# A change to a kernel

A Trainium2 kernel in Tile. Each change is traced through the code before it is run; then its result is given, and at the end why.

## The inputs

From the reference program:

~~~python
D_MODEL = 1024
BATCH = 1
SEQ = 512
DEPTH = 2
CHUNK = 64
Q_BLOCK = 128
ROPE_THETA = 10000.0
EPS = 1e-6
D_FF = 2816
N_BRANCH = 4
MIX_WIDTH = 512
DA_HEADS = 4
DA_QK_DIM = 64
DA_V_DIM = 128
GLA_HEADS = 4
GLA_DK = 64
GLA_DV = 128
GLA_GATE_RANK = 16
GLA_GATE_TAU = 16.0
SSD_HEADS = 8
SSD_HEAD_DIM = 64
SSD_GROUPS = 2
SSD_STATE = 128
SSD_CONV = 4
SSD_INNER = SSD_HEADS * SSD_HEAD_DIM
SSD_CONV_DIM = SSD_INNER + 2 * SSD_GROUPS * SSD_STATE
RW_HEADS = 8
RW_HEAD = 64
RW_DIM = RW_HEADS * RW_HEAD
RW_DECAY_RANK = 64
RW_A_RANK = 64
RW_GATE_RANK = 128
RW_DECAY_SCALE = 0.606531
RW_GN_EPS = 64e-5
DA_SIZES = (DA_HEADS * 2 * DA_QK_DIM, DA_HEADS * 2 * DA_QK_DIM, DA_HEADS * DA_V_DIM)
GLA_SIZES = (GLA_HEADS * GLA_DK, GLA_HEADS * GLA_DK, GLA_HEADS * GLA_DV, GLA_HEADS * GLA_DV, GLA_GATE_RANK)
SSD_SIZES = (SSD_INNER, SSD_CONV_DIM, SSD_HEADS)
RW_SIZES = (RW_DIM, RW_DIM, RW_DIM, RW_DECAY_RANK, RW_A_RANK, RW_GATE_RANK)
GATE_COLS = N_BRANCH * D_MODEL
~~~

The reference program's inputs, by name, type and shape:

~~~text
x: float32 [1, 512, 1024]
ffn1_norm: float32 [2, 1024]
ffn1_wg: float32 [2, 1024, 2816]
ffn1_wu: float32 [2, 1024, 2816]
ffn1_wd: float32 [2, 2816, 1024]
mix_norm: float32 [2, 1024]
w_in: float32 [2, 1024, 10520]
da_lambda_q1: float32 [2, 64]
da_lambda_k1: float32 [2, 64]
da_lambda_q2: float32 [2, 64]
da_lambda_k2: float32 [2, 64]
da_norm: float32 [2, 128]
gla_gate_w2: float32 [2, 16, 256]
gla_gate_b: float32 [2, 256]
gla_norm: float32 [2, 128]
ssd_conv_w: float32 [2, 4, 1024]
ssd_conv_b: float32 [2, 1024]
ssd_dt_bias: float32 [2, 8]
ssd_a_log: float32 [2, 8]
ssd_d: float32 [2, 8]
ssd_norm: float32 [2, 512]
rw_mu: float32 [2, 1792]
rw_w0: float32 [2, 512]
rw_w2: float32 [2, 64, 512]
rw_a0: float32 [2, 512]
rw_a2: float32 [2, 64, 512]
rw_g2: float32 [2, 128, 512]
rw_k_k: float32 [2, 512]
rw_k_a: float32 [2, 512]
rw_r_k: float32 [2, 512]
rw_norm_w: float32 [2, 512]
rw_norm_b: float32 [2, 512]
w_branch: float32 [2, 4, 512, 1024]
gate_b: float32 [2, 4, 1024]
w_out: float32 [2, 1024, 1024]
ffn2_norm: float32 [2, 1024]
ffn2_wg: float32 [2, 1024, 2816]
ffn2_wu: float32 [2, 1024, 2816]
ffn2_wd: float32 [2, 2816, 1024]
final_norm: float32 [1024]
~~~

## The kernel

This version passes the check below. Parts that the changes do not touch are left out, as marked.

~~~python
import math
from contextlib import ExitStack, contextmanager
from functools import partial
import numpy as np
import concourse.bass as bass
import concourse.tile as tile
from concourse import mybir
F32 = mybir.dt.float32
F32R = mybir.dt.float32r
I32 = mybir.dt.int32
AF = mybir.ActivationFunctionType
ALU = mybir.AluOpType
AX = mybir.AxisListType
PSUM = bass.MemoryType.PSUM
DRAM = bass.MemoryType.DRAM
L, S, D, F, NFT = 2, 512, 1024, 2816, 22
EPS = 1e-6
NG, NR = 19, 30
NORM_PRIO = 200
TAIL = 3
SLACK = (1.0, 2.0)
TAGS = (("os", "os", "rs", "rs"), ("oy", "oy", "pb", "pb"))
BANKS = {"pb": 2, "rs": 2, "os": 2, "oy": 2}
GN_EPS = 64e-5
DECAY = 0.606531
NT = 4
NC = 8
DA_Q, DA_K, DA_V = 0, 512, 1024
GLA_Q, GLA_K, GLA_V, GLA_OG, GLA_LR = 1536, 1792, 2048, 2560, 3072
SSD_Z, SSD_XBC, SSD_DT = 3088, 3600, 4624
RW_R, RW_K, RW_V, RW_WA, RW_G = 4632, 5144, 5656, 6168, 6296
GATES = 6424
FEAT = (
    [("rwa", RW_WA), ("rwg", RW_G)]
    + [(f"rw{n}{p}", o + 128 * p) for p in range(4) for n, o in (("r", RW_R), ("k", RW_K), ("v", RW_V))]
    + [("misc", None)]
    + [(f"gq{p}", GLA_Q + 128 * p) for p in range(2)]
    + [(f"gk{p}", GLA_K + 128 * p) for p in range(2)]
    + [(f"xbc{i}", SSD_XBC + 128 * i) for i in range(8)]
    + [(f"gate{i}", GATES + 128 * i) for i in range(32)]
)
FEAT_AT = {n: i for i, (n, _) in enumerate(FEAT)}
TOK = [("dq", DA_Q), ("dk", DA_K), ("dv", DA_V), ("gv", GLA_V), ("og", GLA_OG), ("z", SSD_Z)]
TOK_AT = {n: i for i, (n, _) in enumerate(TOK)}
PRM = {}
# ... lines 46 to 52 left out
NPRM = _n
ROW = {"dt_bias": (0, 8), "a_log": (8, 8), "ssd_d": (16, 8)}
NROW = 24
CST = {}
# ... lines 57 to 63 left out
NCST = _n
class Body:
    def __init__(self, tc, a, layers=L):
        self.tc, self.nc, self.a = tc, tc.nc, a
        self.layers = layers
    def tt(self, out, in0, in1, op, eng=None):
        return (eng or self.nc.vector).tensor_tensor(out=out, in0=in0, in1=in1, op=op)
    def mul(self, out, in0, in1, eng=None):
        return self.tt(out, in0, in1, ALU.mult, eng)
    def add(self, out, in0, in1, eng=None):
        return self.tt(out, in0, in1, ALU.add, eng)
    def sub(self, out, in0, in1, eng=None):
        return self.tt(out, in0, in1, ALU.subtract, eng)
    def ts(self, out, in0, s1, op0, s2=None, op1=None, eng=None):
        kw = {} if op1 is None else {"op1": op1}
        return (eng or self.nc.vector).tensor_scalar(out=out, in0=in0, scalar1=s1, scalar2=s2, op0=op0, **kw)
    def stt(self, out, in0, s, in1, op0, op1):
        return self.nc.vector.scalar_tensor_tensor(out=out, in0=in0, scalar=s, in1=in1, op0=op0, op1=op1)
    def act(self, out, in_, func, **kw):
        return self.nc.scalar.activation(out=out, in_=in_, func=func, **kw)
    def rsqrt(self, y, a, pool, tag):
        nc = self.nc
        shape = list(a.shape)
        t = pool.tile(shape, F32, tag=tag + "t", name=tag + "t")
# ... lines 88 to 93 left out
        for _ in range(3):
# ... lines 95 to 97 left out
    def rsqrt_neg_half(self, hm, pool):
        t = pool.tile([128, 1], F32, tag="nrt", bufs=4, name="nrt")
        y = pool.tile([128, 1], F32, tag="nry", bufs=4, name="nry")
        self.ts(t.bitcast(I32), hm.bitcast(I32), 1, ALU.logical_shift_right)
        self.ts(y.bitcast(I32), t.bitcast(I32), -1.0, ALU.mult, 1597463007.0 + 2.0**30 - 2.0**22, ALU.add)
        for _ in range(3):
            self.stt(t, y, hm[:, 0:1], y, ALU.mult, ALU.mult)
            self.stt(y, t, 1.5, y, ALU.add, ALU.mult)
        return y
    def keep(self, t):
        self.nc.gpsimd.memset(t, 1.0)
        self.nc.gpsimd.memset(t[:, 0:512:64], 0.0)
        return t
    @contextmanager
    def prio(self, d):
        self.tc.cur_priority += d
        yield
        self.tc.cur_priority -= d
    def chained(self, last, fn):
        if last is None:
            return fn()
        with self.tc.issue_after(last.ins):
            return fn()
    def unit(self, ap, lo="dve"):
        nc = self.nc
        raw = self.wp.tile([128, 1024], F32, tag="wraw", name="wraw")
        nc.sync.dma_start(out=raw, in_=ap)
        hi = self.wp.tile([128, 1024], F32R, tag="whi", name="whi")
        low = self.wp.tile([128, 1024], F32R, tag="wlo", name="wlo")
        nc.scalar.copy(hi, raw)
        eng = nc.gpsimd if lo == "pool" else nc.vector
        eng.tensor_tensor(out=low, in0=raw, in1=hi.bitcast(F32), op=ALU.subtract)
        return hi, low
    def mm3(self, ps, lh, ll, rh, rl, first, last):
        mm = self.nc.tensor.matmul
        mm(out=ps, lhsT=lh, rhs=rh, start=first, stop=False)
        mm(out=ps, lhsT=lh, rhs=rl, start=False, stop=False)
        return mm(out=ps, lhsT=ll, rhs=rh, start=False, stop=last)
    def feat(self, ap):
        hi, low = self.unit(ap)
        ps = self.small("pb")
        for k in range(8):
            c = slice(k * 128, (k + 1) * 128)
            self.mm3(ps, hi[:, c], low[:, c], self.xh[:, k, :], self.xl[:, k, :], k == 0, k == 7)
        return ps
    def feat2(self, aps):
        ws = [self.unit(ap, "pool") for ap in aps]
        pss = [self.small("pb") for _ in aps]
        last = None
        for h in range(2):
            n = slice(256 * h, 256 * h + 256)
            for (hi, low), ps in zip(ws, pss):
                for k in range(8):
                    c = slice(k * 128, (k + 1) * 128)
                    last = self.chained(last if k == 0 else None, lambda: self.mm3(
                        ps[:, n], hi[:, c], low[:, c], self.xh[:, k, n], self.xl[:, k, n], k == 0, k == 7))
        return pss
    def tok(self, units, lh, ll, tags=("pb", "pb", "oy", "oy"), tail=0):
        mm = self.nc.tensor.matmul
        pst = [self.small(t) for t in tags]
        nk = 2 * len(units)
        def one(t, k, hi, low):
            lt = slice(t * 128, (t + 1) * 128)
            c = slice((k % 2) * 512, (k % 2 + 1) * 512)
            mm(out=pst[t], lhsT=lh(k)[:, lt], rhs=hi[:, c], start=k == 0, stop=False)
            mm(out=pst[t], lhsT=lh(k)[:, lt], rhs=low[:, c], start=False, stop=False)
            mm(out=pst[t], lhsT=ll(k)[:, lt], rhs=hi[:, c], start=False, stop=k == nk - 1)
        n = len(units) - tail
        for u, ap in enumerate(units[:n]):
            w = self.unit(ap)
            for k in (2 * u, 2 * u + 1):
                for t in range(NT):
                    one(t, k, *w)
        ws = [self.unit(ap) for ap in units[n:]]
        for t in range(NT):
            for j, w in enumerate(ws):
                for k in (2 * (n + j), 2 * (n + j) + 1):
                    one(t, k, *w)
        return pst
    def small(self, name, shape=(128, 512)):
        return self.pp.tile(list(shape), F32, tag=name, bufs=BANKS[name], name=name)
    def gain_row(self, gain, pool):
        g = pool.tile([128, 1024], F32, tag="grow", bufs=1, name="grow")
        self.nc.sync.dma_start(out=g, in_=gain.partition_broadcast(128))
        return g
    def norm(self, *args, **kw):
        with self.prio(-NORM_PRIO):
            self.norm_(*args, **kw)
    def norm_(self, x, gain, pool, out=None, g=None):
        nc = self.nc
        if out is None:
            self.xh = self.xp.tile([128, 8, 512], F32R, tag="xh", name="xh")
            self.xl = self.xp.tile([128, 8, 512], F32R, tag="xl", name="xl")
        if g is None:
            g = self.gain_row(gain, pool)
        for t in range(NT):
            hm = [pool.tile([128, 1], F32, tag=f"hm{h}", bufs=4, name="hm") for h in range(2)]
            for h in range(2):
                junk = pool.tile([128, 512], F32, tag="junk", bufs=1, name="junk")
                ss = pool.tile([128, 1], F32, tag=f"ss{h}", bufs=4, name="ss")
                self.act(junk, x[t][h], AF.Square, accum_out=ss)
                self.ts(hm[h], ss, -0.5 / D, ALU.mult, hm[0][:, 0:1] if h else -0.5 * EPS, ALU.add)
            r = self.rsqrt_neg_half(hm[1], pool)
            xn = [pool.tile([128, 512], F32, tag="xn", bufs=6, name="xn") for _ in range(2)]
            for h in range(2):
# ... lines 203 to 209 left out
                o = (slice(None), slice(4 * h, 4 * h + 4), slice(t * 128, (t + 1) * 128))
                nc.scalar.copy(self.xh[o], ps)
                self.sub(self.xl[o], ps, self.xh[o].bitcast(F32))
    def store_x(self, x, dst):
        for t in range(NT):
            for h in range(2):
                self.nc.sync.dma_start(
                    out=dst[t * 128 : (t + 1) * 128, h * 512 : (h + 1) * 512], in_=x[t][h]
                )
    def load_x(self, src, pool, tag, tiles=range(NT)):
        x = []
        for t in tiles:
            row = []
            for h in range(2):
                v = pool.tile([128, 512], F32, tag=tag, bufs=8, name="x")
                self.nc.sync.dma_start(out=v, in_=src[t * 128 : (t + 1) * 128, h * 512 : (h + 1) * 512])
                row.append(v)
            x.append(row)
        return x
    def ffn(self, i, xsrc, xdst, gain, out=None):
        nc, tc, a = self.nc, self.tc, self.a
        with tc.tile_pool(name=f"ffn{i}", bufs=1, reuse_waits="tile") as fp:
            hh = fp.tile([128, NFT, 512], F32R, name="hh")
            hl = fp.tile([128, NFT, 512], F32R, name="hl")
            for f in range(NFT):
                if f == 0:
                    psg, psu = self.feat2([a["ffn_gu"][i, f, 0], a["ffn_gu"][i, f, 1]])
                else:
                    psg = self.feat(a["ffn_gu"][i, f, 0])
                    psu = self.feat(a["ffn_gu"][i, f, 1])
                s = fp.tile([128, 512], F32, tag="s", bufs=2, name="s")
                self.act(s, psg, AF.Silu)
                self.mul(s, s, psu)
                nc.scalar.copy(hh[:, f, :], s)
                self.sub(hl[:, f, :], s, hh[:, f, :].bitcast(F32))
            x = self.load_x(xsrc, fp, "x")
            for h in range(2):
                units = [a["ffn_d"][i, h, j] for j in range(11)]
                pst = self.tok(units, lambda k: hh[:, k, :], lambda k: hl[:, k, :], TAGS[h], tail=TAIL * h)
                for t in range(NT):
                    self.stt(x[t][h], pst[t], 0.5, x[t][h], ALU.mult, ALU.add)
            if xdst is not None:
                self.store_x(x, xdst)
            self.norm(x, gain, fp, out)
    def p(self, name, i=0, n=1):
        o = PRM[name][0] + i
        return self.prm[:, o : o + n]
    def c(self, name):
        o, w = CST[name]
        return self.cst[:, o : o + w]
    def row(self, name):
        o, w = ROW[name]
        return self.rows[:, o : o + w]
    def mix(self, l, xsrc, xdst, gain):
        nc, tc, a = self.nc, self.tc, self.a
        self.l = l
        self.wf = lambda n: a["win_f"][l, FEAT_AT[n]]
        self.wt = lambda n: [a["win_t"][l, TOK_AT[n], u] for u in range(4)]
        with tc.tile_pool(name=f"mc{l}", bufs=1, reuse_waits="tile") as cp:
            self.cp = cp
            self.cst = cp.tile([128, 1152], F32, name="cst")[:, 0:NCST]
            nc.sync.dma_start(out=self.cst, in_=a["cst"])
            self.prm = cp.tile([128, NPRM], F32, name="prm")
            nc.sync.dma_start(out=self.prm, in_=a["prm"][l])
            self.rows = cp.tile([128, 32], F32, name="rows")[:, 0:NROW]
            nc.sync.dma_start(out=self.rows, in_=a["rows"][l].partition_broadcast(128))
            self.lor = cp.tile([128, 1280], F32, name="lor")
            nc.sync.dma_start(out=self.lor, in_=a["lor"][l])
            self.gtbd, self.bones = (cp.tile([128, 128], F32R, name=n) for n in ("gtbd", "bones"))
            nc.scalar.copy(self.gtbd, self.c("gtbd"))
            nc.scalar.copy(self.bones, self.c("bones"))
            yd = self.dp.tile([4, 128, 4, 512], F32, tag="yd", name="yd")
            gd = self.dp.tile([32, 128, 512], F32, tag="gd", name="gd")
            self.acc, self.done = None, set()
            with ExitStack() as es:
                with tc.tile_pool(name=f"mg{l}", bufs=NG, side="right", reuse_waits="tile") as gp:
                    self.gp = gp
                    self.cotrace([self.first(yd[3]), self.others(yd)], self.filler(yd, gd, es))
                    gp.tile([128, 120], F32, bufs=1, name="fill")
                yp = es.enter_context(tc.tile_pool(name=f"my{l}", bufs=1, side="right", reuse_waits="tile"))
                x = self.load_x(xsrc, yp, "x")
                acc = []
                for _ in self.merge(2, self.yc, gd, yp, acc):
                    pass
                for h in range(2):
                    units = [a["wout"][l, h, u] for u in range(4)]
                    pst = self.tok(units, lambda k: acc[k // 4][0][:, k % 4, :], lambda k: acc[k // 4][1][:, k % 4, :],
                                   TAGS[h], tail=TAIL * h)
                    for t in range(NT):
                        self.add(x[t][h], pst[t], x[t][h])
                self.store_x(x, xdst)
                self.norm(x, gain, yp)
                yp.tile([128, 56], F32, name="fill")
                cp.tile([128, 24], F32, name="fill")
    def first(self, ydst):
        with self.tc.tile_pool(name=f"mr{self.l}", bufs=1, reuse_waits="tile") as rp:
            self.rp = rp
            yield from self.rwkv(ydst)
        self.done.add(3)
    def others(self, yd):
        yield from self.diff_attn(yd[0])
        self.done.add(0)
        yield from self.gla(yd[1])
        self.done.add(1)
        yield from self.ssd()
        self.done.add(2)
    def filler(self, yd, gd, es):
        order = (0, 3, 1, 2)
        ys = {}
        def load(m):
            if not ys:
                self.mp = es.enter_context(self.tc.tile_pool(name=f"mm{self.l}", bufs=1, reuse_waits="tile"))
            ys[m] = self.y_split()
            y = self.mp.tile([128, 4, 512], F32, tag="y", name="y")
            self.nc.sync.dma_start(out=y, in_=yd[m])
            for k in range(4):
                self.nc.scalar.copy(ys[m][0][:, k], y[:, k])
                self.sub(ys[m][1][:, k], y[:, k], ys[m][0][:, k].bitcast(F32))
        for m in order:
            for d in range(8):
                if not ys and {0, 3} <= self.done:
                    load(0)
                self.gate(gd, m * 8 + d)
                yield True
        for n, m in enumerate(order[:3]):
            while not {0, 3, m} <= self.done:
                yield False
            if m not in ys:
                load(m)
            for u, _ in enumerate(self.merge(m, ys[m], gd)):
                nxt = order[n + 1]
                if u == 0 and nxt in self.done and nxt != 2:
                    load(nxt)
                yield True
    def y_split(self):
        return [self.mp.tile([128, 4, 512], F32R, tag=t, bufs=2, name=t) for t in ("yh", "yl")]
    def gate(self, gd, i):
        ps = self.feat(self.wf(f"gate{i}"))
        sg = self.cp.tile([128, 512], F32, tag="sg", bufs=2, name="sg")
        self.act(sg, ps, AF.Sigmoid, bias=self.p("gate_b", i))
        self.nc.sync.dma_start(out=gd[i], in_=sg)
    def cotrace(self, streams, filler):
        pe = 0.0
        ready = [[0.0, i, s] for i, s in enumerate(streams)]
        while ready:
            ready.sort(key=lambda z: z[:2])
            cur = ready[0]
            if cur[0] > pe and next(filler, False):
                pe += 5.2
                continue
            cost = next(cur[2], None)
            if cost is None:
                ready.remove(cur)
                continue
            start = max(cur[0], pe) if cost[0] > 3 else cur[0]
            pe = max(pe, cur[0]) + cost[0]
            cur[0] = start + cost[0] + cost[1] * SLACK[cur[1]]
        for f in filler:
            assert f
    def g2(self, shape=(128, 512), dt=F32, name="g"):
        return self.gp.tile(list(shape), dt, tag="g", name=name)
    def merge(self, m, ys, gd, lp=None, outs=None):
        nc, a, mp = self.nc, self.a, self.mp
        yh, yl = ys
        first = self.acc is None
        if first:
            self.acc = []
        acc = self.acc
        for u in range(4):
            hi, low = self.unit(a["wbr"][self.l, m, u])
            pss = []
            if outs is not None and u == 0:
                pss = [self.small("pb") for _ in range(2)]
                last = None
                for n in (slice(0, 384), slice(384, 512)):
                    for d2, ps in enumerate(pss):
                        for k in range(4):
                            c = slice((d2 * 4 + k) * 128, (d2 * 4 + k + 1) * 128)
                            last = self.chained(last if k == 0 else None, lambda: self.mm3(
                                ps[:, n], hi[:, c], low[:, c], yh[:, k, n], yl[:, k, n], k == 0, k == 3))
            for d2 in range(2):
                d = 2 * u + d2
                sg = mp.tile([128, 512], F32, tag="msg", bufs=6, name="msg")
                nc.sync.dma_start(out=sg, in_=gd[m * 8 + d])
                ps = pss[d2] if pss else self.small("pb")
                for k in range(4) if not pss else ():
                    c = slice((d2 * 4 + k) * 128, (d2 * 4 + k + 1) * 128)
                    self.mm3(ps, hi[:, c], low[:, c], yh[:, k, :], yl[:, k, :], k == 0, k == 3)
                if first:
                    t = mp.tile([128, 512], F32, tag="acc", bufs=8, name="acc")
                    self.mul(t, sg, ps)
                    acc.append(t)
                    continue
                self.mul(sg, sg, ps)
                self.add(acc[d], acc[d], sg)
                if outs is not None:
                    if d % 4 == 0:
                        outs.append([lp.tile([128, 4, 512], F32R, name=n) for n in ("ah", "al")] if d else self.y_split())
                    nc.scalar.copy(outs[-1][0][:, d % 4, :], acc[d])
                    self.sub(outs[-1][1][:, d % 4, :], acc[d], outs[-1][0][:, d % 4, :].bitcast(F32))
            yield 5.2, 0
    def rwkv(self, ydst):
        nc, a, rp = self.nc, self.a, self.rp
        mm = nc.tensor.matmul
        def r2(shape=(128, 512), name="r"):
            return rp.tile(list(shape), F32, tag="r", bufs=NR, name=name)
        def sm(shape, tag, bufs=2):
            return rp.tile(list(shape), F32, tag=tag, bufs=bufs, name=tag)
        mu = self.p("mu", 0, 14)
        omu = rp.tile([128, 14], F32, name="omu")
# ... lines 420 to 423 left out
        def shifted(name, i, ps=None):
            if ps is None:
                ps = self.feat(self.wf(name))
            t = r2(name="sh")
            self.act(t, ps, AF.Identity, scale=mu[:, i : i + 1])
            o = r2(name=name)
            self.act(o[:, 0:1], ps[:, 0:1], AF.Identity, scale=omu[:, i : i + 1])
            self.stt(o[:, 1:512], ps[:, 1:512], omu[:, i : i + 1], t[:, 0:511], ALU.mult, ALU.add)
            return o
        pw, pg = self.feat2([self.wf("rwa"), self.wf("rwg")])
        wa = shifted("rwa", 12, pw)
        self.act(wa[0:64, :], wa[0:64, :], AF.Tanh)
# ... lines 436 to 439 left out
        for ph in range(2):
# ... lines 441 to 444 left out
            nd = self.dp.tile([64, 32, 32], F32, tag="nd", name="nd")
            for pl in range(2):
# ... lines 447 to 509 left out
                qh, ql = (rp.tile([128, 512], F32R, tag="r", bufs=NR, name=n) for n in ("qh", "ql"))
# ... lines 511 to 608 left out
            xd = self.dp.tile([96, 32, 32], F32, tag="xdi", name="xdi")
# ... lines 610 to 645 left out
            yield 1.5, 6.56
            def flip(yc, t):
                ts_ = slice(t * 128, (t + 1) * 128)
                pt = self.small("rs", (128, 2, 2, 64))
                for pl in range(2):
                    for j2 in range(2):
                        for h in range(2):
                            hp = slice(64 * h, 64 * h + 64)
                            mm(out=pt[hp, pl, j2, :], lhsT=yc[hp, j2, pl, :], rhs=self.ident[hp, hp], start=True, stop=True)
                    if t == 0:
                        yo[pl] = r2(name="yo")
                    self.stt(yo[pl][:, ts_], pt[:, pl].rearrange("p j t -> p (j t)"), self.p("nw", 2 * ph + pl),
                             bv[pl][:, ts_], ALU.mult, ALU.add)
            state, late = None, None
            for c in range(NC):
# ... lines 661 to 679 left out
                if c < NC - 1:
# ... lines 681 to 684 left out
                    if c:
                        for pl in range(2):
                            self.stt(new[:, pl, :], step[:, 2, pl, :], fac[:, pl, c : c + 1], sf[:, pl, :], ALU.mult, ALU.add)
                    else:
                        self.mul(new, step[:, 2], fc)
                for pl, h, hp in heads:
# ... lines 691 to 700 left out
                if j2 == 0:
                    yc = r2((128, 2, 2, 64), name="yc")
                mean = sm((128, 2), "mean")
                nc.vector.tensor_reduce(out=mean, in_=step[:, 3], axis=AX.X, op=ALU.add)
                self.ts(mean, mean, -1.0 / 64, ALU.mult)
                self.add(yc[:, j2], step[:, 3], mean.unsqueeze(2).to_broadcast([128, 2, 64]))
                if late is not None:
                    late()
                    late = None
                    yield 0.4, 1.62
                if j2 == 1:
                    y3 = yc.rearrange("p a b v -> p (a b) v")
                    y2 = r2((128, 4, 64), name="y2")
                    self.act(y2, y3, AF.Square)
# ... lines 715 to 719 left out
                    self.mul(y3, y3, rv.unsqueeze(2).to_broadcast([128, 4, 64]))
                    late = partial(flip, yc, c // 2)
            late()
            yield 0.4, 1
# ... lines 724 to 730 left out
    def diff_attn(self, ydst):
# ... lines 732 to 734 left out
        lam_init = 0.8 - 0.6 * math.exp(-0.3 * self.l)
        lam = self.g2((128, 256), name="lam")
        nc.sync.dma_start(out=lam, in_=self.a["lam"][self.l].partition_broadcast(128))
        lt = self.g2((128, 2, 64), name="lt")
        for j in range(2):
            self.mul(lt[:, j, :], lam[:, 128 * j : 128 * j + 64], lam[:, 128 * j + 64 : 128 * j + 128])
        ls = dp.tile([128, 2], F32, name="ls")
        nc.vector.tensor_reduce(out=ls, in_=lt, axis=AX.X, op=ALU.add)
        self.act(ls, ls, AF.Exp)
        nlam = dp.tile([128, 1], F32, name="nlam")
        self.sub(nlam, ls[:, 1:2], ls[:, 0:1])
        self.ts(nlam, nlam, -lam_init, ALU.add)
        gda = dp.tile([128, 1], F32, name="gda")
# ... lines 748 to 752 left out
        def rope(ps, t, sc, sink):
            b = self.g2((128, 8, 2, 32), name="ropeb")
            o = self.g2((128, 16, 32), name="ropeo")
            c16 = cos[:, t : t + 1, :].to_broadcast([128, 16, 32])
            s8 = sin[:, t : t + 1, :].to_broadcast([128, 8, 32])
            p4 = ps.rearrange("p (h s f) -> p h s f", h=8, s=2)
            self.stt(o, ps.rearrange("p (h f) -> p h f", h=16), sc, c16, ALU.mult, ALU.mult)
            self.stt(b[:, :, 0, :], p4[:, :, 1, :], -sc, s8, ALU.mult, ALU.mult)
            self.stt(b[:, :, 1, :], p4[:, :, 0, :], sc, s8, ALU.mult, ALU.mult)
            of = o.rearrange("p h f -> p (h f)")
            self.add(of, of, b.rearrange("p h s f -> p (h s f)"))
            pt = self.small("os", (128, 4, 128))
            for h in range(4):
                nc.tensor.transpose(pt[:, h, :], of[:, h * 128 : (h + 1) * 128], self.ident)
            if isinstance(sink, list):
                for h in range(4):
                    nc.scalar.copy(sink[h][:, t * 128 : (t + 1) * 128], pt[:, h, :])
            else:
                nc.scalar.copy(sink, pt)
        xs = (lambda k: self.xh[:, k, :], lambda k: self.xl[:, k, :])
        pk = self.tok(self.wt("dk"), *xs)
        kT = [self.g2(name="kT") for _ in range(4)]
        yield 20.8, 0.378
        for t in range(NT):
            rope(pk[t], t, 1.0, kT)
            yield 0.4, 0.735
        pq = self.tok(self.wt("dq"), *xs)
        yield 20.8, 0.16
        for t in range(NT):
            q = self.g2((128, 4, 128), name="qT")
            rope(pq[t], t, 0.125, q)
            qT.append(q)
            yield 0.4, 3
        pv = self.tok(self.wt("dv"), *xs)
        v = []
        for t in range(NT):
            vt = self.g2(name="dv")
            nc.scalar.copy(vt, pv[t])
            v.append(vt)
        yield 20.8, 0.702
        for qb in range(NT):
            n = (qb + 1) * 128
            o = self.g2((128, 4, 128), name="dao")
            for h in range(4):
                pr, l2 = [], dp.tile([128, 2], F32, tag="l2", bufs=2, name="l2")
                sc = [self.small("oy") for _ in range(2)]
                for c in range(2):
                    cp_ = slice(64 * c, 64 * c + 64)
                    mm(out=sc[c][:, 0:n], lhsT=qT[qb][cp_, h, :], rhs=kT[h][cp_, 0:n], start=True, stop=True)
                for c, s in enumerate(sc):
                    nc.vector.memset(s[0:64, n - 64 : n], -3.0e38)
                    mx = dp.tile([128, 1], F32, tag="mx", bufs=4, name="mx")
                    nc.vector.tensor_reduce(out=mx, in_=s[:, 0:n], axis=AX.X, op=ALU.max, negate=True)
                    e = self.g2(name="dap")
                    self.act(e[:, 0:n], s[:, 0:n], AF.Exp, bias=mx[:, 0:1], accum_out=l2[:, c : c + 1])
                    pr.append(e)
                r2 = dp.tile([128, 2], F32, tag="r2", bufs=2, name="r2")
                nc.vector.reciprocal(r2, l2)
# ... lines 811 to 816 left out
                at = pr[1].rearrange("p (k q) -> p k q", k=4)
                nc.scalar.copy(at[:, 0 : qb + 1, :], pt[:, 0 : qb + 1, :])
                po = self.small("os", (128, 128))
                last = None
# ... lines 821 to 824 left out
                yield 0.6 + 0.4 * qb, 2 + 0.7 * qb
            sq = self.g2((128, 4, 128), name="dasq")
            self.act(sq, o, AF.Square)
            ss = dp.tile([128, 4], F32, tag="das", bufs=2, name="das")
            nc.vector.tensor_reduce(out=ss, in_=sq, axis=AX.X, op=ALU.add)
            self.ts(ss, ss, 1.0 / 128, ALU.mult, EPS, ALU.add)
            rs = dp.tile([128, 4], F32, tag="dar", bufs=2, name="dar")
# ... lines 832 to 839 left out
    def softplus_neg_abs(self, x, e, u):
        self.act(e, x, AF.Exp, scale=-1.0)
        self.act(x, e, AF.Ln, bias=1.0)
        self.ts(u, e, 1.0, ALU.add)
        self.stt(u, u, 1.0, e, ALU.subtract, ALU.subtract)
        self.act(e, x, AF.Exp, scale=-1.0)
        self.mul(u, u, e)
        self.sub(x, x, u)
    def gla(self, ydst):
        nc, cp = self.nc, self.cp
        mm = nc.tensor.matmul
        xs = (lambda k: self.xh[:, k, :], lambda k: self.xl[:, k, :])
        pm = self.feat(self.wf("misc"))
        misc = self.g2(name="misc")
        nc.scalar.copy(misc[0:64, :], pm[0:64, :])
        pd = self.small("os", (128, 4, 8))
        for t in range(NT):
            nc.tensor.transpose(pd[:, t, :], misc[32:40, t * 128 : (t + 1) * 128], self.ident[32:40, 32:40])
        dx = cp.tile([128, 4, 8], F32, name="dx")
        self.add(dx, pd, self.row("dt_bias").unsqueeze(1).to_broadcast([128, 4, 8]))
        dm = cp.tile([128, 4, 8], F32, name="dm")
        self.ts(dm, dx, 0.0, ALU.max)
        de = cp.tile([128, 4, 8], F32, name="de")
        du = cp.tile([128, 4, 8], F32, name="du")
# ... lines 864 to 870 left out
        for p in range(2):
            px = self.small("os")
            mm(out=px, lhsT=gw2[:, p * 128 : (p + 1) * 128], rhs=misc[0:16, :], start=True, stop=True)
            ax, e, u, mn = (self.g2(name=n) for n in ("ax", "e", "u", "mn"))
            self.act(ax, px, AF.Abs, bias=self.p("gla_b", p))
            self.ts(mn, px, self.p("gla_b", p), ALU.add, 0.0, ALU.min)
            self.softplus_neg_abs(ax, e, u)
            self.sub(mn, mn, ax)
            g = ax
            nc.vector.tensor_tensor_scan(out=g, data0=self.keep(u), data1=mn, initial=0.0, op0=ALU.mult, op1=ALU.add)
            g3 = g.rearrange("p (c t) -> p c t", c=NC)
            yield 0.9, 2.92
            d = cp.tile([128, NC], F32, tag=f"gdec{p}", name="gdec")
            self.act(d, g3[:, :, 63], AF.Exp, scale=1.0 / 16)
            dec.append(d)
            self.sub(
                u.rearrange("p (c t) -> p c t", c=NC), g3, g3[:, :, 32:33].to_broadcast([128, NC, 64])
            )
            self.act(e, u, AF.Exp, scale=1.0 / 16)
            self.act(u, u, AF.Exp, scale=-1.0 / 16)
            pq = self.feat(self.wf(f"gq{p}"))
            self.stt(e, pq, 0.125, e, ALU.mult, ALU.mult)
            self.act(mn, g, AF.Exp, scale=1.0 / 16)
            pk = self.feat(self.wf(f"gk{p}"))
            self.mul(u, u, pk)
            k2 = self.g2(name="k2")
            self.sub(
                k2.rearrange("p (c t) -> p c t", c=NC), g3[:, :, 63:64].to_broadcast([128, NC, 64]), g3
            )
            self.act(k2, k2, AF.Exp, scale=1.0 / 16)
            self.mul(k2, k2, pk)
            yield 10.4, 3.4
            pt = self.small("os", (128, 4, 128))
            for t in range(NT):
                nc.tensor.transpose(pt[:, t, :], k2[:, t * 128 : (t + 1) * 128], self.ident)
            kdt = g.rearrange("p (c f) -> p c f", c=NC)
            pa = self.small("os", (128, 8, 64))
            for h in range(2):
                hp, vp = slice(64 * h, 64 * h + 64), slice(64 - 64 * h, 128 - 64 * h)
                for j in range(2):
                    nc.scalar.copy(kdt[vp, j::2, :], pt[64 * j : 64 * j + 64, :, hp])
                for c in range(NC):
                    cs = slice(c * 64, c * 64 + 64)
                    mm(out=pa[vp, c, :], lhsT=u[hp, cs], rhs=e[hp, cs], start=True, stop=True)
            kd.append(kdt)
            for h in range(2):
                hp, vp = slice(64 * h, 64 * h + 64), slice(64 - 64 * h, 128 - 64 * h)
                w = self.g2((128, 8, 64), name="lq")
                self.stt(w[hp], pq[hp].rearrange("p (c t) -> p c t", c=NC), 0.125,
                         mn[hp].rearrange("p (c t) -> p c t", c=NC), ALU.mult, ALU.mult)
                self.mul(w[vp], pa[vp], self.c("tri")[vp].unsqueeze(1).to_broadcast([64, 8, 64]))
                lq.append(w)
            yield 1.5, 2.8
        pv = self.tok(self.wt("gv"), *xs)
        rv = [self.g2((128, 4, 128), name="rv") for _ in range(NC)]
        for h in range(2):
            hp, vp = slice(64 * h, 64 * h + 64), slice(64 - 64 * h, 128 - 64 * h)
            nc.gpsimd.memset(rv[0][hp, h::2, :], 0.0)
            for c in range(NC):
                nc.scalar.copy(
                    rv[c][vp, h::2, :],
                    pv[c // 2].rearrange("p (a v) -> p a v", a=4)[64 * (c % 2) : 64 * (c % 2) + 64, h::2, :],
# ... lines 933 to 936 left out
        for t in range(NT):
            s = self.g2(name="og")
            self.act(s, po[t], AF.Sigmoid)
            self.mul(s, s, po[t])
            og.append(s)
        yield 20.8, 0
        for t in range(NT):
            n = 2 if t < NT - 1 else 1
            pk = self.small("os", (128, 2, 2, 128))
            for j in range(n):
                for q in range(4):
                    p, h = q // 2, q % 2
                    hp, vp = slice(64 * h, 64 * h + 64), slice(64 - 64 * h, 128 - 64 * h)
                    c = 2 * t + j
                    mm(out=pk[hp, j, p, :], lhsT=kd[p][vp, c, :], rhs=rv[c][vp, q, :], start=True, stop=True)
            for j in range(n):
                c = 2 * t + j
                for q in range(4):
                    p, h = q // 2, q % 2
                    hp = slice(64 * h, 64 * h + 64)
                    if c == 0:
                        nc.vector.tensor_copy(rv[1][hp, q, :], pk[hp, j, p, :])
                    else:
                        self.stt(rv[c + 1][hp, q, :], rv[c][hp, q, :], dec[p][hp, c : c + 1], pk[hp, j, p, :], ALU.mult, ALU.add)
            psy = self.small("oy", (128, 4, 128))
            for q in range(4):
                for j in range(2):
                    c = 2 * t + j
                    mm(out=psy[64 * j : 64 * j + 64, q, :], lhsT=lq[q][:, c, :], rhs=rv[c][:, q, :], start=True, stop=True)
            sq = self.g2((128, 4, 128), name="gsq")
            y3 = psy
            self.act(sq, y3, AF.Square)
            ss = cp.tile([128, 4], F32, tag="gs", bufs=2, name="gs")
            nc.vector.tensor_reduce(out=ss, in_=sq, axis=AX.X, op=ALU.add)
            self.ts(ss, ss, 1.0 / 128, ALU.mult, EPS, ALU.add)
            rs = cp.tile([128, 4], F32, tag="gr", bufs=2, name="gr")
# ... lines 973 to 982 left out
    def ssd(self):
# ... lines 984 to 987 left out
        na = cp.tile([128, 8], F32, name="na")
        self.act(na, self.row("a_log"), AF.Exp)
        da = cp.tile([128, 4, 8], F32, name="da")
        self.stt(da.rearrange("p t h -> p t h"), dt, -1.0, na.unsqueeze(1).to_broadcast([128, 4, 8]), ALU.mult, ALU.mult)
        das = [cp.tile([128, 4, 8], F32R, name=n) for n in ("dah", "dal")]
        nc.scalar.copy(das[0], da)
        self.sub(das[1], da, das[0].bitcast(F32))
        pe = self.small("os", (128, 128))
# ... lines 996 to 998 left out
            for j in range(2):
                c = 2 * t + j
                mm(out=pe[:, 64 + c * 8 : 72 + c * 8], lhsT=self.c("ones2")[:, j * 128 : j * 128 + 128], rhs=da[:, t, :],
                   start=True, stop=True)
        ex = cp.tile([128, 128], F32, name="ex")
        self.act(ex, pe, AF.Exp)
        ea = ex[:, 0:32].rearrange("p (t h) -> p t h", t=4)
        de = ex[:, 32:64].rearrange("p (t h) -> p t h", t=4)
        dc = ex[:, 64:128].rearrange("p (c h) -> p c h", c=8)
        yield 3, 1
        f = []
        for i in range(8):
            ps = self.feat(self.wf(f"xbc{i}"))
            o = self.g2(name="conv")
            w = lambda k: self.p("conv_w", k * 8 + i)
            self.act(o, ps, AF.Identity, scale=w(3), bias=self.p("conv_b", i))
            for k in range(3):
                s = 3 - k
                self.stt(o[:, s:512], ps[:, 0 : 512 - s], w(k), o[:, s:512], ALU.mult, ALU.add)
            sg = self.g2(name="csg")
            self.act(sg, o, AF.Sigmoid)
            self.mul(o, o, sg, nc.gpsimd)
            f.append(o)
            yield 5.2, 0
        xf, bf, cf = f[0:4], f[4:6], f[6:8]
# ... lines 1024 to 1030 left out
        for g in range(2):
            pb = self.small("os", (128, 4, 128))
            for t in range(NT):
                nc.tensor.transpose(pb[:, t, :], bf[g][:, t * 128 : (t + 1) * 128], self.ident)
            bt = self.g2((128, 4, 128), name="bt")
            nc.scalar.copy(bt, pb)
            bts.append(bt)
        sc = self.g2((128, 4, 2, 64), name="sc")
        self.mul(
            sc.rearrange("p t g i -> p (t g) i"), psc.rearrange("p t g i -> p (t g) i"),
# ... lines 1041 to 1045 left out
        for t in range(NT):
            sz = self.g2(name="sz")
            self.act(sz, pz[t], AF.Sigmoid)
            self.mul(sz, sz, pz[t])
            szs.append(sz)
        yield 20.8, 0
        state = None
        for t in range(NT):
# ... lines 1054 to 1057 left out
            p8 = px.rearrange("p k f -> p (k f)").rearrange("p (h f) -> p h f", h=8)
            xc = self.g2((128, 8, 64), name="xc")
            self.mul(xc, p8, dt[:, t, :].unsqueeze(2).to_broadcast([128, 8, 64]))
            xd = self.g2((128, 8, 64), name="xd")
            self.mul(xd, p8, self.row("ssd_d").unsqueeze(2).to_broadcast([128, 8, 64]))
            pl = self.small("os", (128, 512))
            for j in range(2):
                rr = self.g2((128, 8, 64), F32R, name="rr")
                self.mul(
                    rr, das[j][:, t, :].unsqueeze(2).to_broadcast([128, 8, 64]),
                    self.c("tri").unsqueeze(1).to_broadcast([128, 8, 64]), nc.vector if j else nc.gpsimd,
                )
                mm(out=pl, lhsT=self.gtbd, rhs=rr.rearrange("p h i -> p (h i)"), start=j == 0, stop=j == 1)
            xe = self.g2((128, 8, 64), name="xe")
            lm = self.g2((128, 8, 64), name="lm")
            self.act(lm.rearrange("p h i -> p (h i)"), pl, AF.Exp)
            self.mul(xe, xc, de[:, t, :].unsqueeze(2).to_broadcast([128, 8, 64]))
# ... lines 1075 to 1083 left out
            self.add(yi, py1, xd)
            phs = [self.small("oy", (128, 8, 64)) for _ in range(2 if t < NT - 1 else 1)]
            last = None
            for g in range(2):
# ... lines 1088 to 1091 left out
                        rhs=xe[b, 4 * g : 4 * g + 4, :].rearrange("p h f -> p (h f)"), start=True, stop=True))
            states = [state]
            for j, ph in enumerate(phs):
                c = 2 * t + j
                new = self.g2((128, 8, 64), name="hs")
                if c == 0:
                    nc.scalar.copy(new, ph)
                else:
                    self.mul(new, state, dc[:, c, :].unsqueeze(2).to_broadcast([128, 8, 64]), nc.gpsimd)
                    self.add(new, new, ph)
                state = new
                states.append(new)
            py2 = self.small("os", (128, 8, 64))
            last = None
            for g in range(2):
                for j in (1, 0):
                    if states[j] is not None:
                        cs = slice((2 * t + j) * 64, (2 * t + j) * 64 + 64)
                        last = self.chained(last, lambda: mm(out=py2[64 * j : 64 * j + 64, 4 * g : 4 * g + 4, :].rearrange("p h f -> p (h f)"), lhsT=cf[g][:, cs],
                           rhs=states[j][:, 4 * g : 4 * g + 4, :].rearrange("p h f -> p (h f)"), start=True, stop=True))
            lo = 64 if t == 0 else 0
            t2 = lm
            self.mul(t2[lo:], py2[lo:], ea[lo:, t, :].unsqueeze(2).to_broadcast([128 - lo, 8, 64]))
            self.add(yi[lo:], yi[lo:], t2[lo:])
            yield 4, 3
            yf = yi.rearrange("p h f -> p (h f)")
            sz = szs[t]
            self.mul(yf, yf, sz)
            ss = cp.tile([128, 2], F32, tag="ssn", bufs=2, name="ssn")
            for g in range(2):
                self.act(sz[:, g * 256 : g * 256 + 256], yf[:, g * 256 : g * 256 + 256], AF.Square, accum_out=ss[:, g : g + 1])
            self.ts(ss, ss, 1.0 / 256, ALU.mult, EPS, ALU.add)
            rs = cp.tile([128, 2], F32, tag="ssr", bufs=2, name="ssr")
            self.rsqrt(rs, ss, cp, "sd")
            for g in range(2):
                self.ts(yf[:, g * 256 : g * 256 + 256], yf[:, g * 256 : g * 256 + 256], rs[:, g : g + 1], ALU.mult)
            pt = self.small("os", (128, 4, 128))
# ... lines 1129 to 1132 left out
            if t == 0:
                self.yc = self.y_split()
            o = (slice(None), slice(None), slice(t * 128, (t + 1) * 128))
            nc.scalar.copy(self.yc[0][o], s3)
            self.sub(self.yc[1][o], s3, self.yc[0][o].bitcast(F32))
            yield 0.4, 1.28
    def run(self):
        nc, tc, a = self.nc, self.tc, self.a
        with ExitStack() as es:
            ep = lambda **k: es.enter_context(tc.tile_pool(**k))
            kp = ep(name="const", bufs=1)
            kp.tile([128, 96], F32, name="fill")
            self.wp = ep(name="w", bufs=3)
            self.xp = ep(name="xt", bufs=1)
            self.pp = ep(name="psum", bufs=1, space=PSUM)
            self.dp = ep(name="dram", bufs=2, space=DRAM)
            self.ident = kp.tile([128, 128], F32, name="ident")
            with tc.tile_pool(name="x0", bufs=1, reuse_waits="tile") as p0:
                x = self.load_x(a["x"], p0, "x", range(0, 1))
                g = self.gain_row(a["nrm"][0], p0)
                nc.sync.dma_start(out=self.ident, in_=a["ident"])
                x += self.load_x(a["x"], p0, "x", range(1, NT))
                self.norm(x, None, p0, g=g)
            src = a["x"]
            for l in range(self.layers):
                xa = self.dp.tile([512, 1024], F32, tag="xd", name="xa")
                self.ffn(2 * l, src, xa, a["nrm"][3 * l + 1])
                xb = self.dp.tile([512, 1024], F32, tag="xd", name="xb")
                self.mix(l, xa, xb, a["nrm"][3 * l + 2])
                if l < L - 1:
                    xc = self.dp.tile([512, 1024], F32, tag="xd", name="xc")
                    self.ffn(2 * l + 1, xb, xc, a["nrm"][3 * l + 3])
                    src = xc
                else:
                    self.ffn(2 * l + 1, xb, None, a["nrm"][6], a["out"])
def constants():
    f = np.float32
    c = np.zeros((128, NCST), f)
    def put(name, v):
        o, w = CST[name]
        c[:, o : o + w] = np.asarray(v, f).reshape(128, w)
# ... lines 1174 to 1194 left out
def layout(inp):
# ... lines 1196 to 1198 left out
    def cols(w):
        n = w.shape[1] // 128
        return w.reshape(8, 128, n, 128).transpose(2, 1, 0, 3).reshape(n, 128, 1024)
    def rows(w):
        nk, n = w.shape[0] // 128, w.shape[1] // 512
        return w.reshape(nk // 2, 2, 128, n, 512).transpose(3, 0, 2, 1, 4).reshape(n, nk // 2, 128, 1024)
    gu, dn, wf, wt, wb, wo, nrm, prm, row, lam, lor = ([] for _ in range(11))
    for l in range(L):
        for k in (1, 2):
            gu.append(np.stack([cols(g[f"ffn{k}_wg"][l]), cols(g[f"ffn{k}_wu"][l])], 1))
            dn.append(rows(g[f"ffn{k}_wd"][l]))
        w = g["w_in"][l]
        misc = np.zeros((1024, 128), f)
        misc[:, 0:16] = w[:, GLA_LR : GLA_LR + 16]
        misc[:, 32:40] = w[:, SSD_DT : SSD_DT + 8]
        wf.append(np.concatenate([cols(misc if o is None else w[:, o : o + 128]) for _, o in FEAT]))
        wt.append(np.concatenate([rows(w[:, o : o + 512]) for _, o in TOK]))
        b = g["w_branch"][l].reshape(4, 4, 128, 4, 2, 128).transpose(0, 3, 2, 4, 1, 5)
        wb.append(b.reshape(4, 4, 128, 1024))
        wo.append(rows(g["w_out"][l]))
        nrm += [g["ffn1_norm"][l], g["mix_norm"][l], g["ffn2_norm"][l]]
        pm = np.zeros((128, NPRM), f)
        def put(name, v):
            o, n = PRM[name]
            pm[:, o : o + n] = np.asarray(v).reshape(n, 128).T
# ... lines 1224 to 1246 left out
def kernel(**inputs):
# ... lines 1248 to 1252 left out
    for name, v in arrays.items():
        feeds[f"in_{name}"] = v
        aps[name] = nc.dram_tensor(f"in_{name}", v.shape, mybir.dt.from_np(v.dtype), kind="ExternalInput").ap()
    aps["out"] = nc.dram_tensor("out", (S, D), F32, kind="ExternalOutput").ap()
# ... lines 1257 to 1261 left out
~~~

## The check

Each version is built for the chip and then run in the instruction-level simulator with its race detector on. The run must end, and the outputs must be finite and agree with the reference within bounds. A version can fail by a data race, a semaphore race, a deadlock, NaN or inf, wrong values, a read of memory that it has not written, or a refusal by the build. The simulator fills memory that was never written with NaN and refuses most reads of bytes that still belong to an earlier tile. Tile gives a tile its slot at its first write; tiles of one tag take their slots in the order in which the code first writes them, while other ready work may be reordered; a deadlock over slots is found when the kernel is built.

## Change 1, to the kernel above

~~~diff
--- before.py
+++ after.py
@@ -133,9 +133,9 @@
         mm(out=ps, lhsT=lh, rhs=rh, start=first, stop=False)
         mm(out=ps, lhsT=lh, rhs=rl, start=False, stop=False)
         return mm(out=ps, lhsT=ll, rhs=rh, start=False, stop=last)
-    def feat(self, ap):
+    def feat(self, ap, tag="pb"):
         hi, low = self.unit(ap)
-        ps = self.small("pb")
+        ps = self.small(tag)
         for k in range(8):
             c = slice(k * 128, (k + 1) * 128)
             self.mm3(ps, hi[:, c], low[:, c], self.xh[:, k, :], self.xl[:, k, :], k == 0, k == 7)
@@ -342,7 +342,7 @@
                     load(nxt)
                 yield True
     def y_split(self):
-        return [self.mp.tile([128, 4, 512], F32R, tag=t, bufs=2, name=t) for t in ("yh", "yl")]
+        return [self.mp.tile([128, 4, 512], F32R, tag=t, bufs=3, name=t) for t in ("yh", "yl")]
     def gate(self, gd, i):
         ps = self.feat(self.wf(f"gate{i}"))
         sg = self.cp.tile([128, 512], F32, tag="sg", bufs=2, name="sg")
@@ -769,15 +769,23 @@
                     nc.scalar.copy(sink[h][:, t * 128 : (t + 1) * 128], pt[:, h, :])
             else:
                 nc.scalar.copy(sink, pt)
+        def freed(pst):
+            for t in range(2):
+                o = self.g2(name="tk")
+                nc.scalar.copy(o, pst[t])
+                pst[t] = o
+            return pst
         xs = (lambda k: self.xh[:, k, :], lambda k: self.xl[:, k, :])
         pk = self.tok(self.wt("dk"), *xs)
         kT = [self.g2(name="kT") for _ in range(4)]
         yield 20.8, 0.378
+        pk = freed(pk)
         for t in range(NT):
             rope(pk[t], t, 1.0, kT)
             yield 0.4, 0.735
         pq = self.tok(self.wt("dq"), *xs)
         yield 20.8, 0.16
+        pq = freed(pq)
         for t in range(NT):
             q = self.g2((128, 4, 128), name="qT")
             rope(pq[t], t, 0.125, q)
@@ -888,10 +896,10 @@
             )
             self.act(e, u, AF.Exp, scale=1.0 / 16)
             self.act(u, u, AF.Exp, scale=-1.0 / 16)
-            pq = self.feat(self.wf(f"gq{p}"))
+            pq = self.feat(self.wf(f"gq{p}"), "oy")
             self.stt(e, pq, 0.125, e, ALU.mult, ALU.mult)
             self.act(mn, g, AF.Exp, scale=1.0 / 16)
-            pk = self.feat(self.wf(f"gk{p}"))
+            pk = self.feat(self.wf(f"gk{p}"), "oy")
             self.mul(u, u, pk)
             k2 = self.g2(name="k2")
             self.sub(
@@ -1008,7 +1016,7 @@
         yield 3, 1
         f = []
         for i in range(8):
-            ps = self.feat(self.wf(f"xbc{i}"))
+            ps = self.feat(self.wf(f"xbc{i}"), "oy")
             o = self.g2(name="conv")
             w = lambda k: self.p("conv_w", k * 8 + i)
             self.act(o, ps, AF.Identity, scale=w(3), bias=self.p("conv_b", i))
@@ -1101,6 +1109,7 @@
                     self.add(new, new, ph)
                 state = new
                 states.append(new)
+            yield 2.5, 2
             py2 = self.small("os", (128, 8, 64))
             last = None
             for g in range(2):
@@ -1113,7 +1122,7 @@
             t2 = lm
             self.mul(t2[lo:], py2[lo:], ea[lo:, t, :].unsqueeze(2).to_broadcast([128 - lo, 8, 64]))
             self.add(yi[lo:], yi[lo:], t2[lo:])
-            yield 4, 3
+            yield 1.5, 2
             yf = yi.rearrange("p h f -> p (h f)")
             sz = szs[t]
             self.mul(yf, yf, sz)
~~~

### Trace

1. Hunks in order.
 - `feat(self, ap, tag="pb")`: the PSUM tag of a feature product becomes a parameter.
 - `y_split`: `bufs=2` becomes `bufs=3` for tags `yh` and `yl` in pool `mm{l}`, tiles `[128, 4, 512]` F32R.
 - `freed` in `diff_attn`: two `g2` tiles `tk` take copies of `pst[0]` and `pst[1]` (bank tag `pb`). It is called for `pk` and for `pq`.
 - `gla`: `gq{p}` and `gk{p}` go from `pb` to `oy`.
 - `ssd`: the `xbc{i}` products go from `pb` to `oy`.
 - `ssd`: a new `yield 2.5, 2` before `py2`, and `yield 4, 3` becomes `yield 1.5, 2`.

2. `feat` and its tag. `BANKS` gives `oy` two banks, and `small` makes `[128, 512]` F32, 2048 bytes, one bank, the same shape as under `pb`. The matmul writes up to 512 fp32 columns, which one bank holds. The callers that pass no tag keep `pb`. Nothing changes shape here.

3. `freed`. `nc.scalar.copy(o, pst[t])` reads PSUM on ScalarE and writes SBUF, which is legal. The `o` is `(128, 512)` F32, and `rope` rearranges its argument as `"p (h f) -> p h f"` and `"p (h s f)"`, which suits the SBUF tile equally. Who writes `tk` before `rope` reads it? The copy does, over all 512 columns. `pst` is the list that `tok` built, so `pst[t] = o` replaces entries 0 and 1, while 2 and 3 stay in the `oy` banks.

4. Does `g` run out of slots (NG = 19) with two more tiles? For `pk`: 4 `kT`, 2 `tk`, then `ropeb` and `ropeo` per trip, 8, beside earlier holders such as `lam` and `lt`. For `pq`: 4 `kT`, 2 `tk`, up to 4 `qT` and two rope tiles make 12. Both `tk` are read by `rope` at t = 0 and 1 with no dependence on a later `g` tile other than `ropeb`, `ropeo`, `kT` and `qT`. The printed lines show no cycle.

5. `oy` in `gla`. At p = 0, `pq` and `pk` take the two banks. `pk` ends with `self.mul(k2, k2, pk)`, and `pq` with the two `lq` stt lines. Between them, `pt` and `pa` use `os`, not `oy`. At p = 1 the next `pq` needs the first released bank, whose last reader is earlier in the trace. Then `self.tok(self.wt("gv"), *xs)` wants two `oy`, after the p = 1 readers. Does the filler write `oy` in the middle? `gate` and `merge` use `pb` only. rwkv's printed `flip` uses `rs`. No wait runs backwards.

6. `oy` in `ssd`. Trip 0 takes one bank, trip 1 the other, trip 2 the first again, after the Identity activation and three stt lines of trip 0; trip 7 ends the same way. Later `phs` uses `oy` again after those readers. The operands are PSUM reads by ScalarE and VectorE, and the `nc.gpsimd` product reads `o` and `sg`, both SBUF. That closes.

7. The new yield in `ssd`. It sits after `states.append(new)` and before `py2`; the held tiles at that point are `yi`, `lm`, the states and the two `phs` banks already read. The filler that may be traced there takes `pb`, `msg`, `acc` and w slots. `states[j]` and `ea` are written earlier in the same generator. The changed costs only steer `cotrace`.

8. `y_split` slots by use. The calls are `load(0)`, `load(3)`, `load(1)`, `self.yc` at t == 0, and the one in `merge` for `outs` at d == 0: five tiles of each tag per layer, so all three slots are taken. More slots make no new slot wait, but one tile is 4 × 512 × 4 = 8192 bytes per partition, so the two tags grow by 16384 bytes. Does that fit?

9. Which moment is fullest? `mm{l}` enters `es` and stays until the `with` ends, so it overlaps `my{l}`, also entered in `es`. This overlap is needed: `merge(2, ..., yp, acc)` reads `yc` from `mm` while `ah` and `al` live in `yp`. `mg` and `mr` are closed by then.

10. Bytes per partition at that moment, from printed lines.
 - `const`: 384 + 512 = 896.
 - `w`: three tags × 3 × 4096 = 36864.
 - `xt`: `xh` and `xl`, 2 × 16384 = 32768.
 - `mc`: `cst` 4608, `rows` 128, `lor` 5120, `gtbd` and `bones` 1024, `sg` 4096, that is 14976, without `prm` (NPRM not printed), `fill` and the other small tiles.
 - `mm` after the change: `y` 8192, `yh` 24576, `yl` 24576, `msg` 12288, `acc` 16384, that is 86016.
 - `my`: `x` 8 × 2048 = 16384, `ah` and `al` 16384, `grow` 4096, `junk` 2048, `xn` 6 × 2048 = 12288, `fill` 224, that is 51424, without the `[128, 1]` tiles.
 The sum is 222944 bytes, 217.7 KiB, as a lower bound.

11. Against the limit: the Trainium skill's SBUF page gives 224 KiB active on trn2, and about 208 KiB usable after the 16 KiB descriptor scratch, about 212,800 bytes. The lower bound is about 10,100 bytes over. Before the change the same sum was 206560 bytes, 201.7 KiB, leaving about 6,300 bytes for `prm`, the small `mc` tiles and the `[128, 1]` tiles; that agrees with the passing kernel.

12. Can slots be shared to save the 16 KiB? `msg`, `acc`, `yh`, `yl` and `y` are distinct tags in one pool, and each tag holds its own `bufs` slots. `my` lies on the right side and `mm` on the left, both open together, so neither can reuse the other's bytes. `xh` and `xl` sit in a pool open for the whole run. The sum stands.

13. Weighing. The tag moves, the copies and the yields close in the lines quoted. The extra slot of `yh` and `yl` puts the pools open together in the merge phase past usable SBUF on any schedule, and this is met while the kernel is being built, before any instruction runs. The forecast is a refusal by the build for lack of space; the remaining doubt is the exact limit the allocator applies.

Verdict before the run: the build refuses it (chance of passing: 9 in 100).

### Result

The version was refused by the build.

~~~text
ValueError: Not enough space for pool "mm0" with 84 kb per partition, max_allocated=0 in MemoryType.SB. There was 83 kb per partition left
  Pool allocated at kernel.py:321
  line 1267, in kernel: Body(tc, aps).run()
  line 1150, in run: with ExitStack() as es:
~~~

## Trying a fix

Steps 8 to 11 found it: "84 kb" is step 10's 86016 bytes for `mm`, raised by `bufs=3`. The build refuses earlier, opening `mm0` beside `mg0`, with "83 kb" left; `my0` would be larger still. Even one third slot, 8192 bytes, exceeds step 11's spare of about 6,300.

~~~diff
--- before.py
+++ after.py
@@ -343,5 +343,5 @@
                 yield True
     def y_split(self):
-        return [self.mp.tile([128, 4, 512], F32R, tag=t, bufs=3, name=t) for t in ("yh", "yl")]
+        return [self.mp.tile([128, 4, 512], F32R, tag=t, bufs=2, name=t) for t in ("yh", "yl")]
     def gate(self, gd, i):
         ps = self.feat(self.wf(f"gate{i}"))
~~~

Two slots return `mm` to 69632 bytes, 68 KiB, below the 83 kb left, and restore the total that passed beside `my`. The `tk` tiles add no pool bytes because they share the `g` slots. The remaining risk is a slot order that the refusal hid: the moved `oy` banks, two more `g` tiles, or a changed interleaving around `yc`. The printed readers release each of these, so a pass is likely. Chance of passing: 88 in 100.

The patched version passed the check.

The run confirms that two slots per tag let the build finish and the check pass; the patched version was not run on a chip. The patch cures the fault for the check and gives up the third slot, one line of the change. The remaining hunks passed together, so no single one is proven on its own.

## Why change 1 failed

Pools that are open together must fit one partition: the refusal shows this rule, and the Trainium skill's SBUF page gives the usable size. A pool that an `ExitStack` opens late has only what its open neighbours leave. Before the change, two slots per tag kept the pool at 69632 bytes, which fits beside `mg` at the opening and beside `my` in the merge phase.

On a chip. The build refuses this version, so no program exists and nothing reaches a chip.

The trace in hindsight. Steps 8 to 11 decided it, and the sums 51424, 222944 and 206560 recount correctly.

Step 9 picked the overlap with `my`, which is the fullest. The reported space does not fit that one: about 212,800 − 136928, that is about 75,900 bytes or 74.1 KiB, would be the most left there. It fits the earlier overlap with `mg`, which the trace did not sum: the printed tiles leave about 212,800 − 124896, that is about 87,900 bytes or 85.9 KiB, before `prm` and the small `mc` tiles. The overflow beside `my` is a second one by the same sums; the patched version returns that total to 206560.

Step 7 is false in "the two `phs` banks": at t = 3 the code makes one. Its list of held tiles leaves out `szs[t]` and `cf`, which the code reads after the new yield. Its list of the filler's slots also leaves out `sg`, which `gate` takes, and `y`, `yh` and `yl`, which `load` takes.

The result bears out step 13's refusal, but it gives the space left for the pool and not the exact limit.

To carry over. When a change makes a pool larger, by `bufs` or otherwise, add the bytes to each set of pools open beside it, at its opening as well as at the fullest moment.
